# A change to a kernel

A Trainium2 kernel in raw Bass. Each change is traced through the code before it is run; then its result is given, and at the end why.

## The inputs

From the reference program:

~~~python
D_MODEL = 1024
BATCH = 1
SEQ = 1024
DEPTH = 1
DEC_BATCH = 8
DEC_SEQ = 1
PAST_LEN = 8192
PAGE_SIZE = 128
NSA_HEADS = 8
NSA_KV_HEADS = 2
NSA_HPG = NSA_HEADS // NSA_KV_HEADS
HEAD_DIM = 64
NSA_WIDTH = NSA_HEADS * HEAD_DIM
CMP_BLOCK = 32
CMP_STRIDE = 16
CMP_HID = 256
SEL_BLOCK = 64
SEL_TOPN = 16
WINDOW = 512
Q_BLOCK = 64
MLSTM_HEADS = 4
MLSTM_DK = 128
MLSTM_DV = 128
MLSTM_WIDTH = MLSTM_HEADS * MLSTM_DV
MLSTM_CHUNK = 64
FFN_HIDDEN = ((8 * D_MODEL + 3 * 256 - 1) // (3 * 256)) * 256
REL_BUCKETS = 32
REL_MAX_DIST = 1024
N_KV_GROUPS = 6
OFF_QA = 0
OFF_KVA = OFF_QA + NSA_WIDTH
OFF_GA = OFF_KVA + N_KV_GROUPS * NSA_KV_HEADS * HEAD_DIM
OFF_QB = OFF_GA + 3 * NSA_HEADS
OFF_KB = OFF_QB + MLSTM_HEADS * MLSTM_DK
OFF_VB = OFF_KB + MLSTM_HEADS * MLSTM_DK
OFF_IFB = OFF_VB + MLSTM_WIDTH
OFF_OB = OFF_IFB + 2 * MLSTM_HEADS
OFF_MG = OFF_OB + MLSTM_WIDTH
N_IN = OFF_MG + 2 * D_MODEL
NEG = -1e30
BIG = 1e9
EPS = 1e-6
~~~

The reference program's inputs, by name, type and shape:

~~~text
x_prompt: float32 [1, 1024, 1024]
x_sample: float32 [8, 1, 1024]
c_prompt: float32 [1, 1024]
c_sample: float32 [8, 1024]
cache_nsa_kv: float32 [1, 640, 128, 4, 2, 64]
cache_nsa_win: float32 [1, 8, 512, 2, 2, 64]
state_mlstm_C: float32 [1, 8, 4, 128, 128]
state_mlstm_n: float32 [1, 8, 4, 128]
state_mlstm_m: float32 [1, 8, 4]
page_table: int32 [8, 64]
rel_bias: float32 [32, 8]
w_ada: float32 [1, 1024, 6144]
b_ada: float32 [1, 6144]
norm_mix_g: float32 [1, 1024]
norm_ffn_g: float32 [1, 1024]
w_in: float32 [1, 1024, 5408]
mlstm_gate_b: float32 [1, 8]
cmp_pe: float32 [1, 2, 32, 64]
cmp_w1: float32 [1, 2, 32, 64, 256]
cmp_w2: float32 [1, 2, 256, 64]
mlstm_norm_g: float32 [1, 512]
w_branch_a: float32 [1, 512, 1024]
w_branch_b: float32 [1, 512, 1024]
w_out: float32 [1, 1024, 1024]
w_ffn_in: float32 [1, 1024, 5632]
w_ffn_out: float32 [1, 2816, 1024]
w_ada_final: float32 [1024, 2048]
b_ada_final: float32 [2048]
norm_final_g: float32 [1024]
~~~

## The kernel

This version passes the check below. Parts that the changes do not touch are left out, as marked.

~~~python
from contextlib import ExitStack
import numpy as np
import concourse.bass as bass
from concourse import mybir
F32 = mybir.dt.float32
F32R = mybir.dt.float32r
I32 = mybir.dt.int32
U32 = mybir.dt.uint32
ALU = mybir.AluOpType
ACT = mybir.ActivationFunctionType
AX = mybir.AxisListType
P = 128
D = 1024
T = 1024
B = 8
TT = T + B
DK = D // P
NTI = T // P
GT = TT // 3
NG = 3
# ... lines 21 to 33 left out
TOPN = 16
WIN = 512
MH = 4
MD = 128
# ... lines 38 to 49 left out
EPS = 1e-6
# ... lines 51 to 57 left out
    def __init__(self, eng, sem, base=0):
        self.eng, self.sem, self.base, self.n, self.per = eng, sem, base, 0, None
# ... lines 60 to 72 left out
class Core:
    def __init__(self, nc, ins, outs):
        self.nc, self.i, self.o = nc, ins, outs
        self.ctx = ExitStack()
        self.stage_sems = []
    def sem(self, name, start=0):
        s = self.nc.alloc_semaphore(name=name)
        if start:
            self.nc.gpsimd.sem_inc(s, start)
        self.stage_sems.append(s)
        return s
    def lasting_sem(self, name):
        return self.nc.alloc_semaphore(name=name)
    def stage_done(self):
        self.nc.clear_and_free_semaphores(self.stage_sems)
        self.nc.all_engine_barrier()
        self.stage_sems = []
    def sb(self, name, shape, dt=F32, ctx=None):
        return (ctx or self.ctx).enter_context(self.nc.sbuf_tensor(name, shape, dt))
# ... lines 92 to 96 left out
    k.bank = [k.ps(f"bank{n}", [P, 512]) for n in range(8)]
    k.ident = k.sb("ident", [P, P])
    k.ones = k.sb("ones", [P, P])
    k.vecT = k.sb("vecT", [P, NVEC])
    k.modT = k.sb("modT", [P, 64, 9])
    k.modA = k.sb("modA", [P, 3, DK, 9])
# ... lines 103 to 116 left out
def cache_compress(k):
# ... lines 118 to 128 left out
    s_pt, s_const, s_rows, s_vec, s_pe, s_w2 = (k.sem(f"s_c_{x}") for x in ("pt", "const", "rows", "vec", "pe", "w2"))
# ... lines 130 to 137 left out
    with ExitStack() as ctx:
# ... lines 139 to 157 left out
        block = ctx.enter_context(nc.Block())
# ... lines 159 to 182 left out
        def _(sp):
            nc.disable_value_cache = True
            sp.dma_start(pt[:, :], k.i["page_table"].rearrange("b n -> (b n)").rearrange("(o n) -> o n", o=1)).then_inc(s_pt, 16)
            sp.wait_ge(s_pt, 16)
            for t in range(NI):
                load_pages(sp, ET.SP, t, s_psp)
            nc.disable_value_cache = False
            sp.wait_ge(s_kst, 16 * NI)
        @block.gpsimd
        def _(pool):
            nc.disable_value_cache = True
            pool.memset(k.ident[:, :], 0.0).then_inc(s_const, 1)
            pool.memset(k.ones[:, :], 1.0).then_inc(s_const, 1)
            pool.wait_ge(s_const, 2)
            pool.affine_select(out=k.ident[:, :], in_=k.ident[:, :], compare_op=ALU.not_equal, fill=1.0,
                               base=0, pattern=[[-1, P]], channel_multiplier=1).then_inc(s_const, 1)
            pool.wait_ge(s_pt, 16)
            for t in range(NI):
                load_pages(pool, ET.Pool, t, s_pool)
            nc.disable_value_cache = False
        @block.tensor
        def _(pe):
            def turn(kk):
                t, j = kk // NJ, kk % NJ
                for odd in range(2):
                    if kk:
                        pe.wait_ge(s_x, 2 * (kk - 1) + odd + 1)
                    if j == 0 and odd == 0:
                        pe.wait_ge(s_psp[t % 2], 128 * len(MINE[ET.SP]) * (t // 2 + 1))
                        pe.wait_ge(s_pool[t % 2], 128 * len(MINE[ET.Pool]) * (t // 2 + 1))
                    for nt in range(4):
                        mm = pe.transpose(k.bank[6 + odd][:, P * nt:P * nt + P], raw[:, t % 2, nt, 2 * j + odd, :], k.ident[:, :])
                    mm.then_inc(s_tr, 1)
# ... lines 216 to 508 left out
        block = ctx.enter_context(nc.Block())
        @block.sync
        def _(sp):
            for ti in range(NTI):
                if ti >= 3:
                    sp.wait_ge(s_xt, 2 * (ti - 2))
                sp.dma_start(xrow[:, ti % 3], k.i["x_prompt"][0, P * ti:P * ti + P, :]).then_inc(s_x[ti % 3], 16)
                if ti == 0:
                    sp.dma_start(xsrow, k.i["x_sample"].rearrange("b o d -> (b o) d")).then_inc(s_xs, 16)
# ... lines 518 to 533 left out
        def _(dve):
            for f in range(2 * NTI):
                ti, half = f // 2, f % 2
                dve.wait_ge(s_xt, f + 1)
                dve.tensor_copy(xT[:, 4 * half:4 * half + 4, P * ti:P * ti + P],
                                k.bank[f % 4][:, :].rearrange("p (q t) -> p q t", q=4)).then_inc(s_xc, 1)
            dve.wait_ge(s_xt, 2 * NTI + 1)
            dve.tensor_copy(xT[:, :, T:TT], k.bank[4][:, 0:B * DK].rearrange("p (c t) -> p c t", c=DK)).then_inc(s_xc, 1)
def norm(k, tag, src, n, dst, keep=None, load=None, rest=None):
    nc = k.nc
    shift = (0, 24, 48)[n]
    s_sq, s_sum, s_ms, s_rt, s_rstd = (k.sem(f"{x}_{tag}") for x in ("s_sq", "s_sum", "s_ms", "s_rt", "s_rstd"))
    s_sqd, s_mul, s_out, s_smp = (k.sem(f"{x}_{tag}") for x in ("s_sqd", "s_mul", "s_nout", "s_smp"))
    s_rnd, s_rest = k.sem(f"s_nrnd_{tag}"), k.sem(f"s_nrest_{tag}")
    s_keep, s_load = k.sem(f"s_keep_{tag}"), [k.sem(f"s_load{g}_{tag}") for g in range(NG)]
    with ExitStack() as ctx:
        sq = k.sb(f"sq_{tag}", [P, 4, GT], ctx=ctx)
        rs = k.sb(f"rs_{tag}", [P, NG, GT], ctx=ctx)
        tmp = k.sb(f"tmp_{tag}", [P, 4, GT], ctx=ctx)
        block = ctx.enter_context(nc.Block())
        if keep is not None:
            @block.sync
            def _(sp):
                sp.dma_start(keep, src[:, :, :]).then_inc(s_keep, 16)
                for g in range(NG):
                    t = slice(GT * g, GT * g + GT)
                    sp.wait_ge(s_rest, DK * (g + 1))
                    sp.dma_start(k.uH_d[:, :, t], dst[:, :, t].bitcast(F32)).then_inc(k.s_ust, 16)
                    sp.dma_start(k.uL_d[:, :, t], rest[:, :, t].bitcast(F32)).then_inc(k.s_ust, 16)
                sp.wait_ge(s_keep, 16)
        if load is not None:
            @block.sync
            def _(sp):
                for g in range(NG):
                    sp.dma_start(src[:, :, GT * g:GT * g + GT], load[:, :, GT * g:GT * g + GT]).then_inc(s_load[g], 16)
        def squares(eng, g, odd, sem):
            if load is not None:
                eng.wait_ge(s_load[g], 16)
            for c in range(odd, DK, 2):
                f = g * DK + c
                x = src[:, c, GT * g:GT * g + GT]
                if f >= 4:
                    eng.wait_ge(s_sum, f - 3)
                ins = eng.tensor_tensor(sq[:, f % 4, :], x, x, ALU.mult) if odd else eng.activation(sq[:, f % 4, :], x, ACT.Square)
                ins.then_inc(sem, 1)
        @block.scalar
        def _(act):
            def root(g):
                act.wait_ge(s_ms, g + 1)
                act.activation(rs[:, g, :], rs[:, g, :], ACT.Sqrt).then_inc(s_rt, 1)
# ... lines 584 to 615 left out
        def _(pe):
            for g in range(NG):
                for c in range(DK):
                    pe.wait_ge(s_sqd if c % 2 else s_sq, (g * DK + c) // 2 + 1)
                    pe.matmul(k.bank[g][:, 0:GT], k.ones[:, :], sq[:, (g * DK + c) % 4, :],
                              start=(c == 0), stop=(c == DK - 1)).then_inc(s_sum, 1)
# ... lines 622 to 675 left out
def mlstm_project(k):
# ... lines 677 to 683 left out
    with ExitStack() as ctx:
# ... lines 685 to 692 left out
        block = ctx.enter_context(nc.Block())
# ... lines 694 to 719 left out
        def _(pe):
# ... lines 721 to 732 left out
            def turn(r):
                kind, ti = turned[r]
                m = P if ti < NTI else B
                b = k.bank[4 + r % 4]
                if r >= 4:
                    pe.wait_ge(s_trs, r - 3)
                if kind < 2:
                    for h in range(MH):
                        mm = pe.transpose(b[0:m, P * h:P * h + P], (k.kbT, vT)[kind][:, h, tokens(ti)], k.ident[:, :])
                else:
                    mm = pe.transpose(b[0:m, 0:32], smT[:, tokens(ti)], k.ident[0:32, 0:32])
                mm.then_inc(s_tr, 1)
# ... lines 745 to 759 left out
        def _(act):
# ... lines 761 to 768 left out
            for u in range(NU):
                for g in range(NG):
                    t = slice(GT * g, GT * g + GT)
                    dst = (k.qbT[:, u % 4, t], k.kbT[:, u % 4, t], vT[:, u % 4, t], smT[:, t])[u // 4]
# ... lines 773 to 778 left out
        def _(dve):
# ... lines 780 to 783 left out
            def keep(r):
# ... lines 785 to 787 left out
                if kind == 0:
                    dst = k.kb[:, ti, :] if ti < NTI else k.kb_s[:, :]
                elif kind == 1:
                    dst = k.vb[:, ti, :, 0:MD] if ti < NTI else k.vb_s[:, :, 0:MD]
                    b = b.rearrange("p (h d) -> p h d", h=MH)
                else:
                    dst = k.small[:, ti, :] if ti < NTI else k.small_s[:, :]
# ... lines 795 to 812 left out
def mlstm_scan(k):
# ... lines 814 to 819 left out
    s_mu, s_hs, s_sq, s_var, s_rt, s_hm, s_hmp, s_hT, s_hTs, s_hTa, s_st = (
# ... lines 821 to 828 left out
    with ExitStack() as ctx:
# ... lines 830 to 844 left out
        sq = k.sb("msq", [P, MH, P], ctx=ctx)
# ... lines 846 to 861 left out
        block = ctx.enter_context(nc.Block())
# ... lines 863 to 1051 left out
        def _(act):
# ... lines 1053 to 1062 left out
            def squares(i):
                act.wait_ge(s_hs, i + 1)
                if i:
                    act.wait_ge(s_var, i)
                act.activation(sq[:, :, :], hb[:, heads(i), :], ACT.Square).then_inc(s_sq, 1)
# ... lines 1068 to 1092 left out
        def _(pe):
# ... lines 1094 to 1112 left out
            def row(i):
# ... lines 1114 to 1192 left out
def mlstm_decode(k):
# ... lines 1194 to 1197 left out
    s_nT, s_h, s_sum, s_rt, s_st, s_nrow = (k.sem(f"s_d_{x}") for x in ("nT", "h", "sum", "rt", "st", "nrow"))
    with ExitStack() as ctx:
# ... lines 1200 to 1208 left out
        dg = k.sb("ddiag", [B, 2, B, MH], ctx=ctx)
# ... lines 1210 to 1216 left out
        block = ctx.enter_context(nc.Block())
# ... lines 1218 to 1220 left out
        def _(sp):
            sp.dma_start(m0[:, :], k.i["state_mlstm_m"][0]).then_inc(s_in, 16)
            sp.dma_start(n0[:, :], k.i["state_mlstm_n"][0].rearrange("b h d -> (b h) d")).then_inc(s_in, 16)
            sp.dma_start(C[:, :, 0:MD], k.i["state_mlstm_C"][0].rearrange("b h d e -> d (b h) e")).then_inc(s_in, 16)
            sp.wait_ge(s_C, 2 + len(groups))
            sp.dma_start(k.o["C_sample"][0].rearrange("b h d e -> d (b h) e"), C[:, :, 0:MD]).then_inc(s_st, 16)
            sp.wait_ge(s_chain, 4)
            sp.dma_start(k.o["m_sample"][0], mm_[:, :]).then_inc(s_st, 16)
            sp.wait_ge(s_nrow, 1)
            sp.dma_start(k.o["n_sample"][0].rearrange("b h d -> (b h) d"), nrow[:, :]).then_inc(s_st, 16)
            sp.wait_ge(s_st, 48)
# ... lines 1232 to 1285 left out
        def _(act):
            act.wait_ge(s_chain, 1)
            act.activation(g1[:, :], g1[:, :], ACT.Exp, scale=-1.0).then_inc(s_e, 1)
            act.wait_ge(s_e, 1)
            act.activation(g1[:, :], g1[:, :], ACT.Ln, bias=1.0).then_inc(s_e, 1)
            act.wait_ge(s_chain, 7)
            act.activation(ein[:, :, :], ein[:, :, :], ACT.Exp).then_inc(s_e, 1)
            act.wait_ge(s_chain, 19)
            act.activation(t1[:, :, :], t1[:, :, :], ACT.Sqrt).then_inc(s_rt, 1)
        @block.tensor
        def _(pe):
            pe.wait_ge(s_in, 48)
            pe.transpose(k.bank[6][:, 0:BH], n0[:, :], k.ident[0:BH, 0:BH]).then_inc(s_nT, 1)
            pe.wait_ge(s_chain, 8)
            pe.matmul(k.bank[7][:, 0:2 * BH], k.ones[0:B, :], dg[:, :, :, :].rearrange("b a c h -> b (a c h)"), start=True, stop=True).then_inc(s_bcp, 1)
# ... lines 1301 to 1314 left out
            pe.transpose(k.bank[5][0:BH, 0:P], ncol[:, :], k.ident[:, :]).then_inc(s_nT, 1)
            pe.wait_ge(s_chain, 11)
            pe.matmul(k.bank[1][:, 0:BH], k.ones[:, :], prod[:, :, :].rearrange("p h b -> p (h b)"), start=True, stop=True).then_inc(s_h, 1)
            pe.wait_ge(s_chain, 16)
            pe.matmul(k.bank[2][:, 0:BH], k.ones[:, :], hT[:, :, :].rearrange("p h b -> p (h b)"), start=True, stop=True).then_inc(s_sum, 1)
            pe.wait_ge(s_chain, 18)
            pe.matmul(k.bank[3][:, 0:BH], k.ones[:, :], t2[:, :, :].rearrange("p h b -> p (h b)"), start=True, stop=True).then_inc(s_sum, 1)
def nsa_project(k):
# ... lines 1323 to 1326 left out
    s_fill, s_ev, s_tr, s_trs, s_out = (k.sem(f"s_n_{x}") for x in ("fill", "ev", "tr", "trs", "out"))
    s_gate, s_qs, s_u = k.sem("s_n_gate"), k.sem("s_n_qs"), [k.sem(f"s_n_u{g}") for g in range(NG)]
    with ExitStack() as ctx:
# ... lines 1330 to 1336 left out
        block = ctx.enter_context(nc.Block())
        turned = [(n, ti) for n in range(2) for ti in range(NTI + 1)]
        @block.sync
        def _(sp):
# ... lines 1341 to 1359 left out
            sp.dma_start(win[:, 0:WIN - 1, :], old[:, 1:WIN, :]).then_inc(s_out, 16)
            sp.wait_ge(s_trs, len(turned))
            kv = k.o["kv_prompt"][0, 0].rearrange("(c p) v g d -> p c (v g d)", p=P)
            sp.dma_start(kv, k.kv[:, :, 0:512]).then_inc(s_out, 16)
            wp = k.o["win_prompt"][0, 0].rearrange("(c p) v g d -> p c (v g d)", p=P)
            sp.dma_start(wp, k.kv[:, NTI - WIN // P:NTI, 512:768]).then_inc(s_out, 16)
            sp.dma_start(k.o["kv_sample"][0].rearrange("b o v g d -> b (o v g d)"), kv_s[:, 0:512]).then_inc(s_out, 16)
            sp.dma_start(win[:, WIN - 1, :], kv_s[:, 512:768]).then_inc(s_out, 16)
            sp.wait_ge(s_out, 80)
        @block.tensor
        def _(pe):
            def turn(r):
                half, ti = turned[r]
                m = P if ti < NTI else B
                if r >= 4:
                    pe.wait_ge(s_trs, r - 3)
                for n in range(3):
                    mm = pe.transpose(k.bank[4 + r % 4][0:m, P * n:P * n + P], kvT[:, 3 * half + n, P * ti:P * ti + m], k.ident[:, :])
                mm.then_inc(s_tr, 1)
# ... lines 1379 to 1399 left out
        def _(act):
            def round_w(u):
# ... lines 1402 to 1404 left out
                act.activation(wH[:, u % 2], w[:, u % 2], ACT.Copy).then_inc(s_wh, 1)
# ... lines 1406 to 1417 left out
            act.activation(k.ksT[:, :], kvT[:, 2, 0:T], ACT.Copy).then_inc(s_qs, 1)
            act.activation(k.kwT[:, :], kvT[:, 4, 0:T], ACT.Copy).then_inc(s_qs, 1)
        @block.vector
        def _(dve):
            for u in range(NU):
                dve.wait_ge(s_wh, u + 1)
                dve.tensor_tensor(wL[:, u % 2], w[:, u % 2], wH[:, u % 2], ALU.subtract).then_inc(s_wl, 1)
                if u == 4:
                    dve.wait_ge(s_ev, 4 * NG)
                    dve.tensor_copy(k.qTs[:, :, :], k.qT[:, :, T:TT]).then_inc(s_qs, 1)
            for r, (half, ti) in enumerate(turned):
                m = P if ti < NTI else B
                dst = k.kv[:, ti, 384 * half:384 * half + 384] if ti < NTI else kv_s[:, 384 * half:384 * half + 384]
                dve.wait_ge(s_tr, r + 1)
                dve.tensor_copy(dst, k.bank[4 + r % 4][0:m, 0:384]).then_inc(s_trs, 1)
def prompt_compress(k):
    nc = k.nc
    NPP = T // STRIDE
    BG = B * G
    NEAR = PAST // SEL - 13
    s_raw, s_w1, s_w2 = k.sem("s_pr_raw"), [k.sem(f"s_pr_w1{kv}") for kv in range(2)], k.sem("s_pr_w2")
    s_tr, s_xt, s_hid, s_gelu, s_out, s_outs, s_zero = (k.sem(f"s_pr_{x}") for x in ("tr", "xt", "hid", "gelu", "o", "os", "z"))
    s_q0, s_qp, s_pt, s_gt, s_st, s_sig = (k.sem(f"s_ds_{x}") for x in ("q0", "qp", "pt", "gt", "st", "sig"))
    s_const, s_sc, s_ch, s_nm, s_exp, s_p, s_imp = (k.sem(f"s_ds_{x}") for x in ("const", "sc", "ch", "nm", "exp", "p", "imp"))
    s_rows, s_tb, s_ix, s_tbb, s_idx, s_scl = (k.sem(f"s_ds_{x}") for x in ("rows", "tb", "ix", "tbb", "idx", "scl"))
    s_kc = [k.sem(f"s_ds_kc{j}") for j in range(4)]
    with ExitStack() as ctx:
# ... lines 1445 to 1468 left out
        block = ctx.enter_context(nc.Block())
# ... lines 1470 to 1487 left out
        def _(pool):
            pool.memset(qp[:, :], 0.0).then_inc(s_q0, 1)
            pool.memset(gsel[:, :], 1.0).then_inc(s_const, 1)
            pool.iota(iti[:, :], pattern=[[1, P]], base=0, channel_multiplier=0).then_inc(s_const, 1)
            pool.wait_ge(s_const, 2)
            pool.affine_select(out=gsel[:, :], in_=gsel[:, :], compare_op=ALU.is_ge, fill=0.0, base=0,
                               pattern=[[-4, BG]], channel_multiplier=1).then_inc(s_const, 1)
            pool.wait_ge(s_const, 3)
            pool.affine_select(out=gsel[:, :], in_=gsel[:, :], compare_op=ALU.is_ge, fill=0.0, base=3,
                               pattern=[[4, BG]], channel_multiplier=-1).then_inc(s_const, 1)
            pool.memset(hid[:, :, :, :, NCP:NPP], 0.0).then_inc(s_zero, 1)
        @block.tensor
        def _(pe):
# ... lines 1501 to 1535 left out
            for kv in range(2):
# ... lines 1537 to 1545 left out
                mm.then_inc(s_out, 1)
        @block.vector
        def _(dve):
# ... lines 1549 to 1585 left out
            for n in range(TOPN):
                if n >= 2:
                    dve.wait_ge(s_tb, n - 1)
                dve.scalar_tensor_tensor(out=hit[:, n % 2, :], in0=iota[:, :], scalar=ixf[:, n:n + 1],
                                         in1=tokb[:, :, :].rearrange("p a r -> p (a r)"), op0=ALU.is_equal, op1=ALU.mult).then_inc(s_rows, 1)
                if n:
                    dve.wait_ge(s_rows, n)
                    dve.tensor_reduce(tb[:, n - 1:n], hit[:, (n - 1) % 2, :], AX.X, ALU.add).then_inc(s_tb, 1)
            dve.wait_ge(s_rows, TOPN)
            dve.tensor_reduce(tb[:, TOPN - 1:TOPN], hit[:, (TOPN - 1) % 2, :], AX.X, ALU.add).then_inc(s_tb, 1)
            dve.wait_ge(s_tb, TOPN)
            dve.tensor_tensor(tbd[:, :, :], k.ident[0:BG, 0:BG].unsqueeze(2).to_broadcast([BG, BG, TOPN]),
                              tb[:, :].unsqueeze(1).to_broadcast([BG, BG, TOPN]), ALU.mult).then_inc(s_ix, 1)
# ... lines 1599 to 1604 left out
            dve.wait_ge(s_out, 1)
            dve.tensor_copy(k.kcpT[:, :], k.bank[0][:, 0:NPP]).then_inc(s_outs, 1)
            dve.wait_ge(s_out, 2)
            dve.tensor_copy(k.vcp[:, :], k.bank[1][0:NPP, 0:P]).then_inc(s_outs, 1)
        @block.scalar
        def _(act):
# ... lines 1611 to 1617 left out
            act.activation(S[:, :], S[:, :], ACT.Exp, bias=nm[:, :], accum_out=ls[:, :]).then_inc(s_exp, 1)
# ... lines 1619 to 1624 left out
def load_strips(k, sp, heads):
    for j in heads:
        for g in range(G):
            sp.dma_start(k.strip[:, j % 2, g, :], bass.AP(k.biasfwd_d.tensor, (j + 4 * g) * NFWD, [[1, P], [1, T]])).then_inc(k.s_strip[j], 16)
def prompt_attention(k):
# ... lines 1630 to 1633 left out
    s_r, s_rb, s_om, s_o1, s_T, s_pta, s_ptd, s_pv, s_o, s_mz = (k.sem(f"s_pa_{x}") for x in ("r", "rb", "om", "o1", "T", "pta", "ptd", "pv", "o", "mz"))
# ... lines 1635 to 1641 left out
        ns, nw, _ = keys(ti)
# ... lines 1643 to 1660 left out
        ns, nw, _ = keys(ti)
# ... lines 1662 to 1668 left out
    for ti, _ in units:
# ... lines 1670 to 1682 left out
    with ExitStack() as ctx:
# ... lines 1684 to 1686 left out
        PT = k.sb("PTp", [P, 2, 14, G, P], ctx=ctx)
# ... lines 1688 to 1695 left out
        block = ctx.enter_context(nc.Block())
        @block.sync
        def _(sp):
            for j in range(2, 4):
                sp.wait_ge(s_add, adds[NTI * (j - 1)])
                load_strips(k, sp, [j])
            sp.wait_ge(k.s_strip[3], 32)
        @block.gpsimd
        def _(pool):
# ... lines 1705 to 1709 left out
            def factors(u):
# ... lines 1711 to 1713 left out
                if u >= 2:
                    pool.wait_ge(s_T, first_fill[u - 1])
                pool.tensor_tensor(rb[:, u % 2], rr[:, u % 2].rearrange("p g b -> p b g").unsqueeze(3).to_broadcast([P, 3, G, HD]),
                                   gate.unsqueeze(3).to_broadcast([P, 3, G, HD]), ALU.mult).then_inc(s_rb, 1)
            def combine(u):
# ... lines 1719 to 1722 left out
                pool.tensor_tensor(k.oaT[:, j, P * ti:P * ti + P], ob[:, u % 2, 0], ob[:, u % 2, 2], ALU.add).then_inc(s_o, 1)
# ... lines 1724 to 1745 left out
            pool.wait_ge(s_o, NU)
        @block.tensor
        def _(pe):
# ... lines 1749 to 1763 left out
            def turn(u, f):
# ... lines 1765 to 1781 left out
                mm.then_inc(s_T, 1)
# ... lines 1783 to 1814 left out
        def copy(eng, u, f):
# ... lines 1816 to 1818 left out
            eng.wait_ge(s_T, n + 1)
# ... lines 1820 to 1828 left out
            dst = PT[0:w, u % 2, a:a + m].rearrange("p t g q -> p (t g q)")
# ... lines 1830 to 1832 left out
        def _(dve):
            def addmax(u, c):
                ti, j = units[u]
                n = first_chunk[u] + c
                if c == 0:
# ... lines 1838 to 1841 left out
                    if u >= SLOTS:
                        dve.wait_ge(s_T, first_fill[u - 2])
# ... lines 1844 to 1874 left out
            def inverse(u):
                dve.wait_ge(s_exp, u + 1)
                if u >= 2:
                    dve.wait_ge(s_rb, u - 1)
                dve.tensor_scalar(rr[:, u % 2], ls[:, u % 2], 1e-30, None, ALU.max).then_inc(s_r, 1)
                dve.wait_ge(s_r, 2 * u + 1)
                dve.reciprocal(rr[:, u % 2], rr[:, u % 2]).then_inc(s_r, 1)
            def output(u):
# ... lines 1883 to 1885 left out
                if u >= 2:
                    dve.wait_ge(s_o, u - 1)
# ... lines 1888 to 1895 left out
            for u in range(NU):
                for c in range(steps(u)):
                    if u + 2 < NU:
                        addmax(u + 2, c)
                    for f in share(len(fills(units[u][0])), u, c):
                        if (first_fill[u] + f) % 2:
                            dst, src = copy(dve, u, f)
                            dve.tensor_copy(dst, src).then_inc(s_ptd, 1)
# ... lines 1904 to 1911 left out
        def _(act):
# ... lines 1913 to 1927 left out
            for u in range(NU):
                for c in range(steps(u)):
# ... lines 1930 to 1932 left out
                    for f in share(len(fills(units[u][0])), u, c):
                        if (first_fill[u] + f) % 2 == 0:
                            dst, src = copy(act, u, f)
                            act.activation(dst, src, ACT.Copy).then_inc(s_pta, 1)
def decode_attention(k):
    nc = k.nc
    BG = B * G
    NSELK = TOPN * SEL
# ... lines 1941 to 1944 left out
    s_kT, s_kTs, s_wsc, s_nm, s_exp, s_yr, s_y, s_oh, s_scl = (k.sem(f"s_da_{x}") for x in ("kT", "kTs", "wsc", "nm", "exp", "yr", "y", "oh", "scl"))
    s_sT, s_sTd, s_sTa, s_ssc, s_pT, s_pTs, s_o, s_od = (k.sem(f"s_da_{x}") for x in ("sT", "sTd", "sTa", "ssc", "pT", "pTs", "o", "od"))
    with ExitStack() as ctx:
# ... lines 1948 to 1952 left out
        sT = k.sb("dsT", [P, 2, NSELK], ctx=ctx)
# ... lines 1954 to 1963 left out
        yr = k.sb("dyr", [BG, TOPN, 64], ctx=ctx)
# ... lines 1965 to 1967 left out
        block = ctx.enter_context(nc.Block())
# ... lines 1969 to 1971 left out
        def _(sp):
            new = k.o["kv_sample"][0].rearrange("b o v g d -> b (o v g d)")
            for b in range(B):
                sp.dma_start(win[:, b], k.o["win_sample"][0, b].rearrange("(c p) v g d -> p c (v g d)", p=P)).then_inc(s_win[b], 16)
            sp.wait_ge(s_z, 1)
            for b in range(B):
                sp.wait_ge(k.s_gath[b], 16 * G * (TOPN - 1))
                sp.dma_start(kvs[0:SEL, b], k.dsel_d[0:SEL, b].rearrange("p m v g d -> p m (v g d)")).then_inc(s_kv[b], 16)
                sp.dma_start(kvs[SEL:P, b, 0:7], k.dsel_d[SEL:P, b, 0:7].rearrange("p m v g d -> p m (v g d)")).then_inc(s_kv[b], 16)
                sp.dma_start(kvs[SEL:SEL + 1, b, 7, :], new[b:b + 1, 256:512]).then_inc(s_kv[b], 16)
                if b == 1:
                    sp.dma_start(vc[:, :, :, :], k.vc_d).then_inc(s_vc, 16)
# ... lines 1984 to 1998 left out
        def _(dve):
# ... lines 2000 to 2008 left out
            dve.tensor_tensor(yr[:, :, :], gselT[:, :].unsqueeze(1).to_broadcast([BG, TOPN, 64]),
                              k.dixf[:, :].unsqueeze(2).to_broadcast([BG, TOPN, 64]), ALU.mult).then_inc(s_yr, 1)
# ... lines 2011 to 2013 left out
            for a in range(2):
                dve.wait_ge(s_y, a + 1)
                dve.tensor_tensor(oh[:, 8 * a:8 * a + 8, :], k.bank[4 * a][0:112, :].rearrange("p (n r) -> p n r", r=64),
                                  who[0:112, :].unsqueeze(1).to_broadcast([112, 8, 64]), ALU.is_equal).then_inc(s_oh, 1)
# ... lines 2018 to 2028 left out
            for b in range(B):
                dve.wait_ge(s_sT, 2 * b + 1)
                if b >= 2:
                    dve.wait_ge(s_ssc, b - 1)
                dve.tensor_copy(sT[:, b % 2, 0:512], k.bank[turn_banks(b)[0]][:, :]).then_inc(s_sTd, 1)
                if b == 1:
                    turned(0)
            dve.wait_ge(s_o, 1)
# ... lines 2037 to 2049 left out
            dve.wait_ge(s_o, 2)
# ... lines 2051 to 2056 left out
        def _(act):
            for n in range(14):
                act.dma_start(far[H * n:H * n + H, :], k.biasrev_d[0:H, 0:2]).then_inc(s_far, 16)
            for b in range(B):
# ... lines 2061 to 2063 left out
                act.activation(wT[:, b % 2, :], k.bank[2 + b % 2][:, :], ACT.Copy).then_inc(s_kTs, 1)
            act.wait_ge(s_nm, 1)
            act.activation(S[:, 512:1024], S[:, 512:1024], ACT.Exp, bias=nm[:, 0:1], accum_out=ls[:, 1:2]).then_inc(s_exp, 1)
            for b in range(B):
                act.wait_ge(s_sT, 2 * b + 2)
                if b >= 2:
                    act.wait_ge(s_ssc, b - 1)
                act.activation(sT[:, b % 2, 512:1024], k.bank[turn_banks(b)[1]][:, :], ACT.Copy).then_inc(s_sTa, 1)
# ... lines 2072 to 2076 left out
        def _(pe):
            pe.wait_ge(s_yr, 1)
            for a in range(2):
                pe.matmul(k.bank[4 * a][0:112, :], k.ones[0:BG, 0:112], yr[:, 8 * a:8 * a + 8, :].rearrange("p n r -> p (n r)"),
                          start=True, stop=True).then_inc(s_y, 1)
# ... lines 2082 to 2095 left out
            def sel_turn(b):
# ... lines 2097 to 2102 left out
                for a in range(2):
                    for q in range(4):
                        mm = pe.transpose(k.bank[turn_banks(b)[a]][:, P * q:P * q + P], kvs[:, b, 4 * a + q, 0:P], k.ident[:, :])
                    mm.then_inc(s_sT, 1)
# ... lines 2107 to 2148 left out
            mm.then_inc(s_o, 1)
# ... lines 2150 to 2154 left out
            mm.then_inc(s_o, 1)
def add_gated(k, dve, xT, c, g, bank, gate, tmp, sem_x, sem_t, n_t):
    w = GT if g < NG - 1 else T - GT * (NG - 1)
    cs = c if isinstance(c, slice) else bass.ds(c, 1)
    if w < GT:
        dve.wait_ge(sem_t, n_t)
        dve.tensor_tensor(tmp[:, :], bank[:, w:GT], k.modT[:, bass.ds(gate + c, 1), 1:9].rearrange("p o b -> p (o b)"), ALU.mult).then_inc(sem_t, 1)
        dve.wait_ge(sem_t, n_t + 1)
        dve.tensor_tensor(xT[:, cs, T:TT].rearrange("p o b -> p (o b)"), xT[:, cs, T:TT].rearrange("p o b -> p (o b)"), tmp[:, :], ALU.add).then_inc(sem_t, 1)
# ... lines 2164 to 2168 left out
        mm = pe.matmul(out, a[x], b[y], start=start and n == 0, stop=stop and n == 2)
    return mm
def merge(k, mixT):
# ... lines 2172 to 2178 left out
    s_mf, s_sig, s_t = (k.sem(f"s_g_{x}") for x in ("mf", "sig", "t"))
    s_mix = k.sem("s_g_mix", start=2)
    with ExitStack() as ctx:
# ... lines 2182 to 2189 left out
        block = ctx.enter_context(nc.Block())
# ... lines 2191 to 2249 left out
        def _(act):
            def round_block(e, slot, br):
                act.wait_ge(s_wg[br], e * 16 + 16)
                act.activation(wgH[:, slot, br], wg[:, br], ACT.Copy).then_inc(s_wh, 1)
# ... lines 2254 to 2271 left out
        def _(dve):
# ... lines 2273 to 2275 left out
            def unit(i, u, last=False):
# ... lines 2277 to 2280 left out
                for br in range(2):
                    dve.tensor_tensor(tt[:, u % 2, br, :], k.bank[b + 2 + br][:, 0:GT], sig[:, u % 2, br, :], ALU.mult).then_inc(s_t, 1)
                dve.wait_ge(s_t, i * 12 + (2 * u + 2))
# ... lines 2284 to 2303 left out
def mix_out(k, mixT):
# ... lines 2305 to 2309 left out
    with ExitStack() as ctx:
        xT = k.sb("oxT", [P, DK, TT], ctx=ctx)
# ... lines 2312 to 2317 left out
        block = ctx.enter_context(nc.Block())
        @block.sync
        def _(sp):
            for c in range(2):
                sp.dma_start(wr[:, c], wo_v[:, :, P * c:P * c + P]).then_inc(s_wr[c], 16)
            sp.dma_start(xT[:, :, :], k.xT_d).then_inc(s_xin, 16)
            for c in range(2, DK):
                sp.wait_ge(s_wl, c - 1)
                sp.dma_start(wr[:, c % 2], wo_v[:, :, P * c:P * c + P]).then_inc(s_wr[c % 2], 16)
            for c in range(DK):
                sp.wait_ge(s_x, 4 + NG * (c + 1))
                sp.wait_ge(s_xs, 2 * (c + 1))
                sp.dma_start(k.xT_d[:, c, :], xT[:, c, :]).then_inc(s_xst, 16)
            sp.wait_ge(s_xst, 16 * DK)
        @block.tensor
        def _(pe):
            for c in range(DK):
                pe.wait_ge(s_wl, c + 1)
                for g in range(NG):
                    t = slice(GT * g, GT * g + GT)
                    if c == 0:
                        pe.wait_ge(s_ml, DK * (g + 1))
                    pe.wait_ge(s_x, 3 * c + g - 1 if c >= 2 else 1)
                    for kk in range(DK):
                        mm = mm3(pe, k.bank[3 * (c % 2) + g][:, 0:GT], (wrH[:, c % 2, kk, :], wrL[:, c % 2, kk, :]),
                                 (mH[:, kk, t], mL[:, kk, t]), kk == 0, kk == DK - 1)
                    mm.then_inc(s_rf, 1)
        @block.scalar
        def _(act):
            def round_w(c):
                act.wait_ge(s_wr[c % 2], 16 * (c // 2 + 1))
                if c >= 2:
                    act.wait_ge(s_rf, NG * (c - 1))
                act.activation(wrH[:, c % 2], wr[:, c % 2], ACT.Copy).then_inc(s_wh, 1)
            round_w(0)
            for g in range(NG):
                for c in range(DK):
                    act.activation(mH[:, c, GT * g:GT * g + GT], mixT[:, c, GT * g:GT * g + GT], ACT.Copy).then_inc(s_mh, 1)
            for c in range(1, DK):
                round_w(c)
        @block.vector
        def _(dve):
# ... lines 2360 to 2363 left out
            for g in range(NG):
                for c in range(DK):
                    t = slice(GT * g, GT * g + GT)
# ... lines 2367 to 2370 left out
            for c in range(DK):
                for g in range(NG):
                    dve.wait_ge(s_rf, NG * c + g + 1)
                    add_gated(k, dve, xT, c, g, k.bank[3 * (c % 2) + g], 16, tmp, s_x, s_xs, 2 * c)
                if c + 2 < DK:
                    rest_w(c + 2)
def split(k, u, uH, uL):
    nc = k.nc
    s_h, s_l = k.sem("s_sp_h"), k.sem("s_sp_l")
    with nc.Block() as block:
        @block.scalar
        def _(act):
            for c in range(DK):
                act.activation(uH[:, c], u[:, c], ACT.Copy).then_inc(s_h, 1)
        @block.vector
        def _(dve):
            for c in range(DK):
                dve.wait_ge(s_h, c + 1)
                dve.tensor_tensor(uL[:, c], u[:, c], uH[:, c], ALU.subtract).then_inc(s_l, 1)
            dve.wait_ge(s_l, DK)
def ffn(k, xT, uH, uL):
# ... lines 2392 to 2401 left out
    with ExitStack() as ctx:
        hH = k.sb("fhH", [P, 2, TT], F32R, ctx=ctx)
        hL = k.sb("fhL", [P, 2, TT], F32R, ctx=ctx)
# ... lines 2405 to 2407 left out
        wo = k.sb("fwo", [P, 2, D], ctx=ctx)
        woH = k.sb("fwoH", [P, 2, D], F32R, ctx=ctx)
        woL = k.sb("fwoL", [P, 2, D], F32R, ctx=ctx)
# ... lines 2411 to 2413 left out
        block = ctx.enter_context(nc.Block())
# ... lines 2415 to 2439 left out
        def _(pe):
            with pe.Fori(0, NS) as i:
                for u in range(6):
                    j, g = u // NG, u % NG
                    t = slice(GT * g, GT * g + GT)
# ... lines 2445 to 2453 left out
                for g in range(NG):
                    t = slice(GT * g, GT * g + GT)
# ... lines 2456 to 2464 left out
        def _(act):
            def round_in(n, slot, half):
                act.wait_ge(s_wi[half], n * 16 + 16)
                act.activation(wiH[:, slot, half], wi[:, half], ACT.Copy).then_inc(s_wh, 1)
            def segment(i, last):
                for u in range(6):
# ... lines 2471 to 2476 left out
                    if u in (2, 3):
                        act.wait_ge(s_wo[u - 2], i * 16 + 16)
                        act.activation(woH[:, u - 2], wo[:, u - 2], ACT.Copy).then_inc(s_oh, 1)
# ... lines 2480 to 2485 left out
        def _(dve):
# ... lines 2487 to 2489 left out
            def segment(i, last):
                for u in range(6):
                    j, g = u // NG, u % NG
                    t = slice(GT * g, GT * g + GT)
                    dve.wait_ge(s_silu, i * 6 + (u + 1))
                    dve.wait_ge(s_hl, i * 6 + (u + 1))
                    dve.tensor_tensor(hm[:, u % 2, :], k.bank[2 * (u % 2) + 1][:, 0:GT], sl[:, u % 2, :], ALU.mult).then_inc(s_hm, 1)
                    dve.wait_ge(s_hm, i * 6 + (u + 3))
                    dve.tensor_copy(hH[:, j, t], hm[:, u % 2, :]).then_inc(s_hh, 1)
                    dve.wait_ge(s_hh, i * 6 + (u + 1))
                    dve.tensor_tensor(hL[:, j, t], hm[:, u % 2, :], hH[:, j, t], ALU.subtract).then_inc(s_hl, 1)
                    if g < 2 and not (last and j == 1):
                        rest_in(i * 2 + (j + 1), 1 - j, g)
                    if u in (2, 3):
                        dve.wait_ge(s_oh, i * 2 + (u - 1))
                        dve.tensor_tensor(woL[:, u - 2], wo[:, u - 2], woH[:, u - 2], ALU.subtract).then_inc(s_ol, 1)
                for g in range(NG):
                    for c in range(DK):
                        n = DK * g + c
                        dve.wait_ge(s_yf, i * 24 + (n + 1))
                        add_gated(k, dve, xT, c, g, k.bank[4 + n % 4], 40, tmp, s_x, s_xs, i * 16 + (2 * c + 1))
            for half in range(2):
                rest_in(0, 0, half)
# ... lines 2513 to 2553 stand in the diff
        shared_buffers(k)
        k.xT_d = k.dram("xT_d", (P, DK, TT))
        k.uH_d = k.dram("uH_d", (P, DK, TT))
        k.uL_d = k.dram("uL_d", (P, DK, TT))
        cache_compress(k)
        k.stage_done()
        with ExitStack() as actx:
            k.hbT = k.sb("hbT", [P, MH, TT], ctx=actx)
            k.small = k.sb("small", [P, NTI, 32], ctx=actx)
            k.small_s = k.sb("small_s", [B, 32], ctx=actx)
            k.qTs = k.sb("qTs", [P, 4, B], ctx=actx)
            with ExitStack() as ctx:
                k.qbT = k.sb("qbT", [P, MH, TT], ctx=ctx)
                k.kbT = k.sb("kbT", [P, MH, TT], ctx=ctx)
                k.kb = k.sb("kb", [P, NTI, 512], ctx=ctx)
                k.kb_s = k.sb("kb_s", [B, 512], ctx=ctx)
                k.vb = k.sb("vb", [P, NTI, MH, MD + 1], ctx=ctx)
                k.vb_s = k.sb("vb_s", [B, MH, MD + 1], ctx=ctx)
                with ExitStack() as uctx:
                    k.s_ust = k.lasting_sem("s_ust")
                    k.uH = k.sb("uH", [P, DK, TT], F32R, ctx=uctx)
                    k.uL = k.sb("uL", [P, DK, TT], F32R, ctx=uctx)
                    with ExitStack() as xctx:
                        xT = k.sb("xT", [P, DK, TT], ctx=xctx)
                        load_x(k, xT)
                        k.stage_done()
                        norm(k, "mix", xT, 0, k.uH, keep=k.xT_d, rest=k.uL)
                        k.stage_done()
                    mlstm_project(k)
                    k.stage_done()
                mlstm_scan(k)
                k.stage_done()
                mlstm_decode(k)
                k.stage_done()
            k.oaT = k.sb("oaT", [P, 4, TT], ctx=actx)
# ... lines 2589 to 2594 left out
            with ExitStack() as dctx:
                k.qT = k.sb("qT", [P, 4, TT], ctx=dctx)
                k.kv = k.sb("kv", [P, NTI, 768], ctx=dctx)
                k.ksT = k.sb("ksT", [P, T], ctx=dctx)
                k.kwT = k.sb("kwT", [P, T], ctx=dctx)
                k.kcpT = k.sb("kcpT", [P, T // STRIDE], ctx=dctx)
                k.vcp = k.sb("vcp", [T // STRIDE, P], ctx=dctx)
                nsa_project(k)
                k.stage_done()
                k.strip = k.sb("strip", [P, 2, G, T], ctx=dctx)
# ... lines 2605 to 2607 left out
                k.stage_done()
                prompt_attention(k)
                k.stage_done()
            decode_attention(k)
            k.stage_done()
            sctx.close()
            mixT = k.sb("mixT", [P, DK, TT], ctx=actx)
            merge(k, mixT)
            k.stage_done()
            mix_out(k, mixT)
            k.stage_done()
        with ExitStack() as ctx:
            xT = k.sb("xT2", [P, DK, TT], ctx=ctx)
            with ExitStack() as uctx:
                uH = k.sb("u2H", [P, DK, TT], F32R, ctx=uctx)
                uL = k.sb("u2L", [P, DK, TT], F32R, ctx=uctx)
                with ExitStack() as nctx:
                    uT = k.sb("u2T", [P, DK, TT], ctx=nctx)
                    norm(k, "ffn", xT, 1, uT, load=k.xT_d)
                    k.stage_done()
                    split(k, uT, uH, uL)
# ... lines 2629 to 2638 stand in the diff
        "norm_ffn_g", "w_in", "mlstm_gate_b", "cmp_pe", "cmp_w1", "cmp_w2", "mlstm_norm_g", "w_branch_a",
        "w_branch_b", "w_out", "w_ffn_in", "w_ffn_out", "w_ada_final", "b_ada_final", "norm_final_g"]
_OUTS = [("y_prompt", (1, T, D)), ("y_sample", (B, 1, D)),
         ("kv_prompt", (1, 1, T, 4, G, HD)), ("kv_sample", (1, B, 1, 4, G, HD)),
         ("win_prompt", (1, 1, WIN, 2, G, HD)), ("win_sample", (1, B, WIN, 2, G, HD)),
         ("C_prompt", (1, 1, MH, MD, MD)), ("n_prompt", (1, 1, MH, MD)), ("m_prompt", (1, 1, MH)),
         ("C_sample", (1, B, MH, MD, MD)), ("n_sample", (1, B, MH, MD)), ("m_sample", (1, B, MH))]
def kernel(**inputs):
    import numpy as _np
    import concourse.bacc as _bacc
    from concourse import mybir as _mybir
    from concourse.bass_utils import run_bass_kernel_spmd as _run
    nc = _bacc.Bacc("TRN2", target_bir_lowering=False, num_devices=1)
    arrays, ins, outs = {}, {}, {}
    for name in _INS:
        a = _np.ascontiguousarray(inputs[name])
        arrays[f"in_{name}"] = a
# ... lines 2656 to 2661 left out
~~~

## The check

Each version is built for the chip and then run in the instruction-level simulator with its race detector on. The run must end, and the outputs must be finite and agree with the reference within bounds. A version can fail by a data race, a semaphore race, a deadlock, NaN or inf, wrong values, a read of memory that it has not written, or a refusal by the build. The simulator fills memory that was never written with NaN and refuses most reads of bytes that still belong to an earlier tile. The race detector takes semaphore waits and drains, with what follows from them, as order. Queue order serves between TensorE's matmuls and transposes, except in the row-tile case below; on another engine it does not order a compute instruction's write after an earlier compute instruction's read, whatever the distance. It also counts as data races, when nothing orders them, two engines on one PSUM bank and 32-partition quadrant, reads included; two matmuls from different row tiles of one tiling mode into one bank and quadrant; and two Pool instructions in which different Q7 cores both read or both write the same 16 partitions, the cores being counted from each operand's start partition. A wait on an engine's compute instruction covers its earlier compute instructions. Most reads of SBUF or PSUM bytes last written under another tensor's name are refused, padding included.

## Change 1, to the kernel above

~~~diff
--- before.py
+++ after.py
@@ -2513,41 +2513,126 @@
             with dve.Fori(0, NS - 1) as i:
                 segment(i, False)
             segment(NS - 1, True)
-def store_y(k, yT):
+def norm_store(k, xT):
     nc = k.nc
-    s_t, s_c, s_o = k.sem("s_y_t"), k.sem("s_y_c"), [k.sem(f"s_y_o{j}") for j in range(2)]
+    RING = 3
+    s_dg, s_row, s_rows, s_sT, s_ss, s_T, s_sq = (k.sem(f"s_ns_{x}") for x in ("dg", "row", "rows", "sT", "ss", "T", "sq"))
+    s_sum, s_ms, s_rt, s_rs, s_y, s_yd, s_yp = (k.sem(f"s_ns_{x}") for x in ("sum", "ms", "rt", "rs", "y", "yd", "yp"))
+    s_out = [k.sem(f"s_ns_out{j}") for j in range(RING)]
     with ExitStack() as ctx:
-        yr = k.sb("yr", [P, 2, D], ctx=ctx)
+        dg = k.sb("fdg", [P, 2, DK, P], ctx=ctx)
+        row = k.sb("frow", [P, 2, D], ctx=ctx)
+        srow = k.sb("fsrow", [B, 2, D], ctx=ctx)
+        y = k.sb("fy", [P, RING, D], ctx=ctx)
+        junk = k.sb("fjunk", [P, 2, 512], ctx=ctx)
+        sq = k.sb("fsq", [P, NTI + 1, 2], ctx=ctx)
+        rs = k.sb("frs", [P, NTI + 1], ctx=ctx)
         block = ctx.enter_context(nc.Block())
-        @block.tensor
-        def _(pe):
-            for f in range(2 * (NTI + 1)):
-                ti, half = f // 2, f % 2
-                m = P if ti < NTI else B
-                if f >= 4:
-                    pe.wait_ge(s_c, f - 3)
-                for q in range(4):
-                    mm = pe.transpose(k.bank[f % 4][0:m, P * q:P * q + P], yT[:, 4 * half + q, P * ti:P * ti + m], k.ident[:, :])
-                mm.then_inc(s_t, 1)
-        @block.vector
-        def _(dve):
-            for f in range(2 * (NTI + 1)):
-                ti, half = f // 2, f % 2
-                m = P if ti < NTI else B
-                dve.wait_ge(s_t, f + 1)
-                if ti >= 2 and half == 0:
-                    dve.wait_ge(s_o[ti % 2], 16 * (ti // 2))
-                dve.tensor_copy(yr[0:m, ti % 2, 512 * half:512 * half + 512], k.bank[f % 4][0:m, :]).then_inc(s_c, 1)
+        factor, shift = k.modA[:, 2], k.modT[:, 48:48 + DK]
+        def rows(ti):
+            return P if ti < NTI else B
         @block.sync
         def _(sp):
             for ti in range(NTI + 1):
-                sp.wait_ge(s_c, 2 * ti + 2)
+                if ti % 2 == 0:
+                    sp.wait_ge(s_yp, ti // 2 + 1)
+                else:
+                    sp.wait_ge(s_yd, ti // 2 + 1)
+                dst = k.o["y_prompt"][0, P * ti:P * ti + P, :] if ti < NTI else k.o["y_sample"].rearrange("b o d -> (b o) d")
+                sp.dma_start(dst, y[0:rows(ti), ti % RING]).then_inc(s_out[ti % RING], 16)
+            for j in range(RING):
+                sp.wait_ge(s_out[j], 16 * len(range(j, NTI + 1, RING)))
+        @block.tensor
+        def _(pe):
+            def turn(ti):
+                m = rows(ti)
+                if ti >= 2:
+                    pe.wait_ge(s_y, 2 * (ti - 1))
+                for half in range(2):
+                    for q in range(4):
+                        mm = pe.transpose(k.bank[2 * (ti % 2) + half][0:m, P * q:P * q + P], xT[:, 4 * half + q, P * ti:P * ti + m], k.ident[:, :])
+                    mm.then_inc(s_T, 1)
+            turn(0)
+            turn(1)
+            pe.wait_ge(s_dg, 2)
+            for a in range(2):
+                for half in range(2):
+                    pe.matmul(k.bank[4 + 2 * a + half][:, :], k.ones[:, :], dg[:, a, 4 * half:4 * half + 4].rearrange("p c t -> p (c t)"),
+                              start=True, stop=True).then_inc(s_row, 1)
+            for ti in range(2, NTI):
+                turn(ti)
+            pe.wait_ge(s_rows, 4)
+            for a in range(2):
+                for c in range(DK):
+                    mm = pe.transpose(k.bank[4 + 2 * a + c // 4][0:B, P * (c % 4):P * (c % 4) + P], (factor, shift)[a][:, c, 1:9], k.ident[:, :])
+            mm.then_inc(s_sT, 1)
+            turn(NTI)
+        @block.scalar
+        def _(act):
+            def squares(ti):
+                m = rows(ti)
+                for half in range(2):
+                    act.wait_ge(s_T, 2 * ti + half + 1)
+                    act.activation(junk[0:m, half], k.bank[2 * (ti % 2) + half][0:m, :], ACT.Square, accum_out=sq[0:m, ti, half:half + 1]).then_inc(s_sq, 1)
+            def root(ti):
+                m = rows(ti)
+                act.wait_ge(s_ms, ti + 1)
+                act.activation(rs[0:m, ti:ti + 1], rs[0:m, ti:ti + 1], ACT.Sqrt).then_inc(s_rt, 1)
+            squares(0)
+            root(0)
+            for n in range(4):
+                act.wait_ge(s_row, n + 1)
+                act.activation(row[:, n // 2, 512 * (n % 2):512 * (n % 2) + 512], k.bank[4 + n][:, :], ACT.Copy).then_inc(s_rows, 1)
+            for ti in range(1, NTI + 1):
+                squares(ti)
+                root(ti)
+                if ti == 4:
+                    act.wait_ge(s_sT, 1)
+                    for n in range(4):
+                        act.activation(srow[:, n // 2, 512 * (n % 2):512 * (n % 2) + 512], k.bank[4 + n][0:B, :], ACT.Copy).then_inc(s_ss, 1)
+        @block.vector
+        def _(dve):
+            def inverse(ti):
+                m = rows(ti)
+                r = rs[0:m, ti:ti + 1]
+                dve.wait_ge(s_sq, 2 * ti + 2)
+                dve.tensor_tensor(r, sq[0:m, ti, 0:1], sq[0:m, ti, 1:2], ALU.add).then_inc(s_sum, 1)
+                dve.wait_ge(s_sum, ti + 1)
+                dve.tensor_scalar(r, r, 1.0 / D, EPS, ALU.mult, ALU.add).then_inc(s_ms, 1)
+                dve.wait_ge(s_rt, ti + 1)
+                dve.reciprocal(r, r).then_inc(s_rs, 1)
+            def scaled(ti):
+                m = rows(ti)
+                dve.wait_ge(s_rs, ti + 1)
+                if ti == 0:
+                    dve.wait_ge(s_rows, 4)
+                if ti == NTI:
+                    dve.wait_ge(s_ss, 4)
+                if ti >= RING:
+                    dve.wait_ge(s_out[ti % RING], 16 * (ti // RING))
+                a = row if ti < NTI else srow
+                for half in range(2):
+                    h = slice(512 * half, 512 * half + 512)
+                    dve.scalar_tensor_tensor(out=y[0:m, ti % RING, h], in0=k.bank[2 * (ti % 2) + half][0:m, :], scalar=rs[0:m, ti:ti + 1],
+                                             in1=a[0:m, 0, h], op0=ALU.mult, op1=ALU.mult).then_inc(s_y, 1)
+                if ti % 2:
+                    dve.wait_ge(s_y, 2 * ti + 2)
+                    dve.tensor_tensor(y[0:m, ti % RING], y[0:m, ti % RING], a[0:m, 1], ALU.add).then_inc(s_yd, 1)
+            for a in range(2):
+                dve.tensor_tensor(dg[:, a], k.ident[:, :].unsqueeze(1).to_broadcast([P, DK, P]),
+                                  (factor, shift)[a][:, :, 0:1].to_broadcast([P, DK, P]), ALU.mult).then_inc(s_dg, 1)
+            inverse(0)
+            for ti in range(NTI + 1):
+                scaled(ti)
                 if ti < NTI:
-                    sp.dma_start(k.o["y_prompt"][0, P * ti:P * ti + P, :], yr[:, ti % 2, :]).then_inc(s_o[ti % 2], 16)
-                else:
-                    sp.dma_start(k.o["y_sample"].rearrange("b o d -> (b o) d"), yr[0:B, ti % 2, :]).then_inc(s_o[ti % 2], 16)
-            sp.wait_ge(s_o[0], 16 * 5)
-            sp.wait_ge(s_o[1], 16 * 4)
+                    inverse(ti + 1)
+        @block.gpsimd
+        def _(pool):
+            for ti in range(0, NTI + 1, 2):
+                m = rows(ti)
+                a = row if ti < NTI else srow
+                pool.wait_ge(s_y, 2 * ti + 2)
+                pool.tensor_tensor(y[0:m, ti % RING], y[0:m, ti % RING], a[0:m, 1], ALU.add).then_inc(s_yp, 1)
 def build(nc, ins, outs):
     k = Core(nc, ins, outs)
     with k.ctx:
@@ -2629,10 +2714,7 @@
                     k.stage_done()
                 ffn(k, xT, uH, uL)
                 k.stage_done()
-            uT = k.sb("yT", [P, DK, TT], ctx=ctx)
-            norm(k, "final", xT, 2, uT)
-            k.stage_done()
-            store_y(k, uT)
+            norm_store(k, xT)
             k.stage_done()
 _INS = ["x_prompt", "x_sample", "c_prompt", "c_sample", "cache_nsa_kv", "cache_nsa_win", "state_mlstm_C",
         "state_mlstm_n", "state_mlstm_m", "page_table", "rel_bias", "w_ada", "b_ada", "norm_mix_g",
~~~

### Trace

1. The diff, in order.
   - `store_y` goes, with `yr`, `s_t`, `s_c`, `s_o[0..1]`, its transposes into banks 0-3, its DVE copies and its stores.
   - `norm_store` comes: SBUF `dg`, `row`, `srow`, `y` (3 slots), `junk`, `sq`, `rs`; fourteen scalar semaphores plus `s_out[0..2]`.
   - SP: stores of y slot `ti % RING`, gated by `s_yp` (even) or `s_yd` (odd).
   - PE: `turn(ti)` into banks `2*(ti%2)+half` (0-3); matmuls of `dg` into banks 4-7; sample transposes into banks 4-7, rows 0:B.
   - ACT: squares with accumulator, roots, `row` copies, `srow` copies inside the loop at `ti == 4`.
   - DVE: `dg`, then `inverse` and `scaled`; Pool: the shift add for even tiles.
   - `build`: `yT`, the norm "final" and `store_y` are replaced by `norm_store(k, xT)`.

2. Operands and space. The new buffers take per partition 8 KiB `dg`, 8 KiB `row`, 8 KiB `srow`, 12 KiB `y`, 4 KiB `junk`; the removed `yT` alone was 8*1032*4 = 33024 bytes, and the norm's three buffers go as well, so growth is small. Matmul outputs are 512 fp32, exactly one bank. Pool touches only `y`, `row` and `srow`, all SBUF; the Trainium skill's PSUM page bars GpSimd from PSUM, and none is named. `scalar_tensor_tensor` has one PSUM tensor input and one SBUF input, both starting at partition 0. Nothing illegal shows.

3. Who writes the new reads? `dg` is written by two DVE ops; PE waits `s_dg` 2. `row` is written by four ACT copies, after `s_row` n+1; DVE waits `s_rows` 4 in `scaled(0)`, and Pool reaches `row` through `s_y`. `srow` rows 0:8 come from four copies counted by `s_ss`, with DVE waiting 4 at `ti == NTI`. `sq[0:m, ti]` is filled before `s_sq` 2*ti+2. The writers of `modA[:, 2]` and `modT[:, 48:56]` are in left-out lines; the shift offset 48 matches `(0, 24, 48)[2]` in `norm`.

4. Does a bank get overwritten or shared? `turn(2)` waits `s_y` 2, both halves of `scaled(0)`; that op waited `s_rs` 1, which follows `s_rt` 1, `s_ms` 1 and `s_sq` 2, so ACT's reads of banks 0-1 are over too. `turn(7)` waits `s_y` 12 by `2 * (ti - 1)`, which is tile 5's second half, on the same banks 2-3. Sample transposes wait `s_rows` 4, after ACT has drained banks 4-7. In a pair, ACT reads half 0 while PE fills half 1, in another bank. Closed by the `s_y` and `s_rows` waits.

5. The y ring. `scaled(3)` takes slot 0 and waits `s_out[0]` 16; the store of tile 0 waited `s_yp` 1. `scaled(8)` takes slot 2 and waits `s_out[2]` 32, the stores of tiles 2 and 5. SP at tile 5 waits `s_yd` 3 (tiles 1, 3, 5), and at tile 8 `s_yp` 5 (tiles 0, 2, 4, 6, 8). End counts are 48 per slot, with three stores each. The in-place odd add waits `s_y` 2*ti+2 first. Each next store on a slot follows the wait on the previous one, so the counts cannot mix.

6. In-place `rs` and the reused `junk`. `rs[:, ti]` goes add, `s_sum`, scale, `s_ms`, sqrt, `s_rt`, reciprocal, `s_rs`: every handover has its wait. `junk[:, half]` is rewritten by ACT for tile ti+1 after `root(ti)` waited `s_ms` ti+1, which itself followed `s_sq` 2*ti+2. The rewrite is ordered.

7. Does every wait get its increment? First trips: `turn(0)` and `turn(1)` are free; PE waits `s_dg` 2, which DVE gives before `inverse(0)`. The four matmuls raise `s_row` to 4. ACT does `squares(0)`, `root(0)` on `s_ms` 1, then the row copies, giving `s_rows` 4. DVE does `inverse(0)`, `scaled(0)`; `s_y` reaches 2 and `turn(2)` runs. No cycle yet.

8. Middle trips. DVE's order is scaled(0), inverse(1), scaled(1), inverse(2) and so on. ACT's loop is squares(1), root(1), ..., squares(4), root(4), and then, still in trip 4, `act.wait_ge(s_sT, 1)`. At that point ACT has posted `s_sq` 10 and `s_rt` 5. DVE can finish `inverse(4)` and `scaled(4)`, leaving `s_y` = 10, and then stands in `inverse(5)` at `dve.wait_ge(s_sq, 12)`.

9. Where does `s_sT` come from? Its only increment is `mm.then_inc(s_sT, 1)` in PE's block, after `for ti in range(2, NTI): turn(ti)`. NTI = 1024 // 128 = 8, so PE must first finish turns 2 to 7. `turn(6)` waits `s_y` 10, which arrives. `turn(7)` waits `s_y` 12, needing both halves of `scaled(5)`.

10. The circle. `scaled(5)` waits `s_rs` 6, given by `inverse(5)`, which needs `s_sq` 12, given by `squares(5)` on ACT. `squares(5)` is in trip 5, behind the `s_sT` wait of trip 4. The sample transposes raising `s_sT` lie behind `turn(7)` on PE. So ACT waits for PE, PE for DVE, DVE for ACT. Could an instruction overtake? The Trainium skill's TensorE page lets only LDWEIGHTS be pulled ahead and keeps matmuls in program order; ScalarE and VectorE are strict FIFO. No other line increments `s_sT`, `s_y` or `s_sq`.

11. SP and Pool cannot free it: Pool's last possible add is tile 4's, SP then waits `s_yd` 3, which tile 5 would give. Stores up to tile 4 land.

12. Weighing: steps 2 to 6 leave no race, unwritten read or build refusal in the printed lines. Steps 8 to 10 give a three-engine cycle that holds on every schedule, with `s_y` at 10 of 12, `s_sq` at 10 of 12 and `s_sT` at 0 of 1. The forecast is that the run stops there and never ends.

Verdict before the run: it deadlocks (chance of passing: 3 in 100).

### Result

The version deadlocked.

~~~text
DeadlockException: Deadlock detected!
simulate(): machine quiescent with 57 timeline(s) still parked — deadlock:
  core 0 I-31173: parked on SemWait { wait: SyncWait { sync_type: semaphore, id: 125, ant_name: Some("s_ns_yd"), wait_mode: sem_ge_imm, wait_value: Some(3), wait_reg: None }, receive_overhead_ns: 0 }
  core 0 I-31252: parked on SemWait { wait: SyncWait { sync_type: semaphore, id: 124, ant_name: Some("s_ns_y"), wait_mode: sem_ge_imm, wait_value: Some(12), wait_reg: None }, receive_overhead_ns: 29 }
~~~

## Trying a fix

Steps 8 to 11 found this: `s_ns_y` at 12 is `turn(7)` on PE, `s_ns_yd` at 3 is SP's tile 5. The message prints only two of 57 parked timelines. ACT must take `s_sT` after the squares that free `turn(7)`; shifting its trip suffices.

~~~diff
--- before.py
+++ after.py
@@ -2587,5 +2587,5 @@
                 squares(ti)
                 root(ti)
-                if ti == 4:
+                if ti == NTI - 1:
                     act.wait_ge(s_sT, 1)
                     for n in range(4):
~~~

ACT now posts `s_sq` 16 and `s_rt` 8 before waiting for `s_sT`. Thus `scaled(5)` frees `turn(7)`, and the sample transposes follow it with `s_rows` already 4. The `srow` copies still precede `scaled(8)`, which waits `s_ss` 4; `turn(8)` needs only `s_y` 14. No count or space changes. The remaining risk is a hidden fault in the tail, or wrong values from the left-out writers of `modA` and `modT`. Chance of passing: 91 in 100.

The patched version passed the check.

The run confirms that no cycle remains in the simulator; the patched version was not run on a chip. The patch cures the fault and gives up only the earlier place of the `srow` copies, now just before `squares(8)`. The try's "must take `s_sT` after the squares" is too strong: PE's sample transposes could instead go after `turn(3)`, needing `s_rows` 4 and `s_y` 4.

## Why change 1 failed

The deciding rule is in-order issue on each queue, from the Trainium skill's TensorE page: MATMULs stay in program order, ScalarE and VectorE are strict FIFO. A chip would therefore hang too (not run).

In `store_y`, PE and DVE met in one loop order, and PE waited only for copies of earlier fills. No one-off handoff stood across the two loops.

The trace in hindsight. Steps 8 to 10 decided it, and step 11 foresaw where SP would stand. One remark is off: step 2 calls the growth small, but the new buffers take 41068 bytes per partition where `yT` and the norm's three buffers took 48160, so the stage shrinks; the verdict does not rest on it. Step 3 left the writers of `modA` and `modT` to left-out lines; the patched version still reads the same slices and passes, which settles that doubt for the simulator. The same pass supports the closures in steps 2 to 6 on the ring, the banks and the space, since the patch changes only the trip in which ACT waits for `s_sT` and copies `srow`. No second fault showed.

To carry over. When a stage adds a one-off handoff inside pipelined loops, find the trip in which the consumer waits for it, and check that nothing ahead of the increment on the producer's queue needs, directly or through another engine, work that the consumer does only after that wait.
